# A change to a kernel

A Trainium2 kernel in Tile. Each change is traced through the code before it is run; then its result is given, and at the end why.

## The inputs

From the reference program:

~~~python
D_MODEL = 1024
BATCH = 1
SEQ = 256
DEPTH = 2
GRID_W = 64
CTX_LEN = 256
HEAD_DIM = 64
N_SLOTS = D_MODEL // HEAD_DIM
CONV_CH = D_MODEL // 2
CONV_W = 3
NA_HEADS = N_SLOTS // 2
NA_ROWS = 8
NA_COLS = 16
SWA_HEADS = N_SLOTS // 2
SWA_KV_HEADS = max(1, SWA_HEADS // 4)
SWA_WINDOW = 128
BLOCK = 128
DIFF_HEADS = N_SLOTS // 4
D_FF = 256 * math.ceil(8 * D_MODEL / 3 / 256)
N_EXPERTS = 8
TOP_K = 2
D_FF_EXPERT = D_FF // 2
ROPE_THETA = 10000.0
EPS = 1e-6
NEG = -1e30
N_EVEN = (DEPTH + 1) // 2
N_ODD = DEPTH // 2
NA_W = NA_HEADS * HEAD_DIM
EV_Q = 3 * CONV_CH + NA_W
EV_KV = 2 * NA_W
EV_OUT = CONV_CH + NA_W
C_Q = SWA_HEADS * HEAD_DIM
C_KV = SWA_KV_HEADS * HEAD_DIM
D_QK = DIFF_HEADS * 2 * HEAD_DIM
D_V = DIFF_HEADS * 2 * HEAD_DIM
OD_Q = C_Q + D_QK
OD_KV = 2 * C_KV + D_QK + D_V
OD_OUT = C_Q + D_V
NORM_EPS = 1e-6
D_FF_2 = 2816
CONV_CH_2 = 1024
CONV_WIDTH = 31
SSM_D_INNER = 1024
SSM_HEAD_DIM = 64
SSM_HEADS = SSM_D_INNER // SSM_HEAD_DIM
SSM_GROUPS = 2
def setup_inputs(seed=0):
    out = dict(first_inputs(seed))
    for name, value in second_inputs(seed + 1).items():
        if name != "x":
            out[name + "_2"] = value
    return out
def setup_inputs(seed=0):
    import zlib
    import numpy as np
    out = dict(_drawn_inputs(seed))
    spreads = {}
    factors = {'ev_q_g': 8.0,
     'ev_k_g': 8.0,
     'ev_rpb': 8.0,
     'od_cq_g': 8.0,
     'od_ck_g': 8.0,
     'od_sink': 8.0,
     'od_dq_g': 6.592,
     'od_dk_g': 3.808,
     'od_lam_q1': 2.892,
     'od_lam_k2': 4.086,
     'od_subln_g': 3.364,
     'conv_dw_b_2': 2.708,
     'conv_ln_b_2': 5.211,
     'ssm_conv_b_2': 3.173}
    for name, (base, spread) in spreads.items():
        noise = np.random.default_rng([zlib.crc32(name.encode()), seed]).standard_normal(out[name].shape)
        drawn = base * np.exp(spread * noise) if base else spread * noise
        out[name] = jnp.asarray(drawn.astype(out[name].dtype))
    for name, factor in factors.items():
        out[name] = (out[name] * factor).astype(out[name].dtype)
    return out
~~~

## The kernel

This version passes the check below. Parts that the changes do not touch are left out, as marked.

~~~python
import math
from collections import deque
from contextlib import ExitStack, nullcontext
import numpy as np
import concourse.bass as bass
import concourse.tile as tile
from concourse import mybir
from concourse._compat import with_exitstack
F32 = mybir.dt.float32
F32R = mybir.dt.float32r
I32 = mybir.dt.int32
AF = mybir.ActivationFunctionType
# ... lines 13 to 124 left out
class Net:
    def __init__(self, ctx, tc, ins, out, stop=None):
        self.tc, self.nc, self.I, self.out, self.stop = tc, tc.nc, ins, out, stop
        E = ctx.enter_context
        self.cp = E(tc.tile_pool(name="cst", bufs=1))
# ... lines 130 to 132 left out
        self.a8_p = E(tc.tile_pool(name="a8", bufs=12))
        self.t4_p = E(tc.tile_pool(name="t4", bufs=4))
        self.t2_p = E(tc.tile_pool(name="t2", bufs=8))
        self.s_p = E(tc.tile_pool(name="small", bufs=20))
        self.ps_p = E(tc.tile_pool(name="ps", bufs=8, space=bass.MemoryType.PSUM))
# ... lines 138 to 152 left out
    def a8(self, shape, dt, name):
        return self.a8_p.tile(shape, dt, name=name, tag="a8")
    def t4(self, shape, name, dt=F32):
        return self.t4_p.tile(shape, dt, name=name, tag="t4")
    def t2(self, shape, name, dt=F32):
        return self.t2_p.tile(shape, dt, name=name, tag="t2")
    def sm(self, n, name, dt=F32):
        tag, bufs = ("s8", 20) if n <= 8 else ("s32", 8)
        return self.s_p.tile([128, n], dt, name=name, tag=tag, bufs=bufs)
    def ps(self, shape, name):
        return self.ps_p.tile(shape, F32, name=name, tag="ps")
    def mm(self, out, lhsT, rhs, start=True, stop=True):
        self.nc.tensor.matmul(out, lhsT, rhs, start=start, stop=stop)
    def tr(self, out, in_):
        self.nc.tensor.transpose(out, in_, self.ident)
    def mm3(self, out, a, b, start, stop):
        self.mm(out, a[0], b[0], start, False)
        self.mm(out, a[0], b[1], False, False)
        self.mm(out, a[1], b[0], False, stop)
# ... lines 172 to 179 left out
    def pin(self, **n):
        for kind, k in n.items():
            got = self.pinned[kind][:k]
            while len(got) < k:
                got.append(self.a8([128, 2048], F32 if kind == "r" else F32R, "wx" + kind))
# ... lines 185 to 192 left out
    def unit(self, parts, kt, big=False):
        cols = sum(n for _, n in parts)
        raw = self.a8([128, kt, cols], F32, "wbr") if big else self.wtile("r", [128, kt, cols], F32)
        o = 0
        for ap, n in parts:
            self.nc.sync.dma_start(raw[:, :, o:o + n], ap.rearrange("(k p) c -> p k c", p=128))
            o += n
        return raw
    def halves(self, raw):
        kt, cols = raw.shape[1:]
        h, l = [self.wtile(x, [128, kt, cols], F32R) for x in "hl"]
        step = max(1, 1024 // cols)
        for k in range(0, kt, step):
            ks = slice(k, min(k + step, kt))
            with self.tc.issue_after(self.guard.ins) if self.guard else nullcontext():
                self.split(h[:, ks], l[:, ks], raw[:, ks])
# ... lines 209 to 213 left out
    def rsqrt(self, ss, n, scale, ss0=None):
        v = self.nc.vector
        x = self.sm(n, "rx")
        if ss0 is None:
            v.tensor_scalar(x, ss, scale, EPS, op0=OP.mult, op1=OP.add)
        else:
            x0 = self.sm(1, "rx0")
            v.tensor_scalar(x0, ss0, scale, EPS, op0=OP.mult, op1=OP.add)
            v.tensor_scalar(x, ss, scale, x0, op0=OP.mult, op1=OP.add)
        i = self.sm(n, "ri", I32)
        v.tensor_scalar(i, x.bitcast(I32), 1, None, op0=OP.logical_shift_right)
        y = self.sm(n, "ry")
# ... lines 226 to 228 left out
        else:
            x2 = self.sm(1, "rx2")
            v.tensor_scalar(x2, x, -0.5, None, op0=OP.mult)
            x = x2
        t = self.sm(n, "rt")
# ... lines 234 to 241 left out
    def sumsq(self, src, ss=None):
        ss = self.sm(1, "ssq") if ss is None else ss
# ... lines 244 to 249 left out
    def consts(self):
        nc, I = self.nc, self.I
        self.cm = self.cp.tile([128, C_N], F32, name="cm")
        nc.sync.dma_start(self.cm[:, 0:128], I["k_cm"][:, 0:128])
        self.ident = self.cm[:, C_ID:C_ID + 128]
        self.ones_r = self.cp.tile([128, 128], F32R, name="ones")
        self.ones = self.ones_r.bitcast(F32)
        total = sum(n for rows in VEC_ROWS for _, _, n in rows)
        self.vec = self.cp.tile([128, total], F32, name="vec")
        self.mod = self.cp.tile([128, 48 * 3 + 16], F32, name="mod")
# ... lines 260 to 263 left out
        for rows in VEC_ROWS:
            self.vbase.append(c)
            for name, sel, n in rows:
                self.vcol[(name, sel)] = c
                c += n
    def rows_in(self, rows, t):
        nc, I = self.nc, self.I
        o = 0
        for name, sel, n in rows:
            a = I[name]
            if sel == "h":
                nc.sync.dma_start(t[o:o + 1, 0:64], a)
                nc.sync.dma_start(t[o:o + 1, 64:128], a)
            else:
                if isinstance(sel, int):
                    a = a[sel]
                elif isinstance(sel, tuple):
                    a = a[0][sel[0]:sel[1]]
# ... lines 282 to 288 left out
    def rows_t(self, got, dst):
        t, n = got
        p = self.ps([128, 128], "vps")
        self.nc.tensor.transpose(p[:, :n], t[:n, :], self.ident[:n, :n])
# ... lines 293 to 295 left out
    def v(self, name, sel, k, n=1):
        c = self.vcol[(name, sel)] + k
# ... lines 298 to 301 left out
        per = 512 // nt
# ... lines 303 to 322 left out
    def opnd(self, name, nk=8, nt=256):
        h = self.a8([128, nk, nt], F32R, name + "h")
        l = self.a8([128, nk, nt], F32R, name + "l")
# ... lines 326 to 334 left out
    def swiglu(self, lhs, nff, w1, w2, ntt, done, enter=None, lead=1, tail=2, pre=None, rs=None):
        nc = self.nc
        chunks = [(c, min(256, nff - c)) for c in range(0, nff, 256)]
        nkt, n_ = nff // 128, len(chunks)
        acc, hid, hh, w2u, pairs = {}, {}, {}, {}, {}
        def units(i):
            c0, n = chunks[i]
            return self.wunits(lambda r0, r1: w1(r0, r1, c0, n))
        def first(i, tt, us):
            n = chunks[i][1]
            p = self.ps([128, 2 * n], "gu")
            self.block(p, lhs, tt, us)
            g = self.t2([128, n], "sg")
            if rs is None:
                nc.scalar.activation(g, p[:, 0:n], AF.Silu)
                nc.vector.tensor_mul(g, g, p[:, n:2 * n])
            else:
                nc.scalar.activation(g, p[:, 0:n], AF.Silu, scale=rs[tt])
                nc.vector.scalar_tensor_tensor(g, p[:, n:2 * n], rs[tt], g, op0=OP.mult, op1=OP.mult)
            hid[i, tt] = g
        def turn(i):
            kt = chunks[i][1] // 128
            tp = self.ps([128, kt, ntt * 128], "ht")
            for tt in range(ntt):
                g = hid.pop((i, tt))
                for k in range(kt):
                    self.tr(tp[:, k, tt * 128:(tt + 1) * 128], g[:, k * 128:(k + 1) * 128])
            if ntt == 2:
                if i // 2 not in pairs:
                    pairs[i // 2] = self.a8([128, 2, 2, 2, 256], F32R, "hid")
                h, l = (pairs[i // 2][:, i % 2, j, 0:kt] for j in range(2))
            else:
                h, l = (self.t2([128, kt, 128], "hh", F32R) for j in range(2))
            self.split(h, l, tp)
            hh[i] = (h, l)
        def second(i, tt):
            c0, n = chunks[i]
            kt = n // 128
            if i not in w2u:
                w2u[i] = self.wunit([(w2[c0:c0 + n, :], 1024)], kt)
            h, l = hh[i]
            ts = slice(tt * 128, (tt + 1) * 128)
            for half in range(2):
                if i == 0:
                    acc[tt, half] = self.ps([128, 512], "acc")
                cs = slice(half * 512, half * 512 + 512)
                for k in range(kt):
                    self.mm3(acc[tt, half], (h[:, k, ts], l[:, k, ts]), (w2u[i][0][:, k, cs], w2u[i][1][:, k, cs]),
                             c0 + k == 0, c0 // 128 + k == nkt - 1)
                if c0 + n == nff:
                    done(tt, half, acc[tt, half])
            self.tick()
        us = [pre or units(0)]
        if enter:
            enter(0)
        us += [units(i) for i in range(1, lead)]
        for tt in range(ntt):
            if enter and tt:
                enter(tt)
            for i in range(lead):
                first(i, tt, us[i])
        del us
        for i in range(1, lead):
            turn(i - 1)
        for i in range(lead, n_):
            u = units(i)
            for tt in range(ntt):
                first(i, tt, u)
            turn(i - 1)
            if 2 <= i and i - 2 < n_ - tail:
                for tt in range(ntt):
                    second(i - 2, tt)
        for i in range(max(0, n_ - tail), n_ - 1):
            second(i, 0)
        turn(n_ - 1)
        second(n_ - 1, 0)
        for tt in range(1, ntt):
            for i in range(max(0, n_ - tail), n_):
                second(i, tt)
    def silu_c(self):
        nc, I = self.nc, self.I
        t = self.t2([16, 128], "crow")
        nc.scalar.dma_start(t[0:8, :], I["c"][0].rearrange("(r c) -> r c", c=128))
        nc.scalar.dma_start(t[8:16, :], I["c_ctx"].rearrange("(r c) -> r c", c=128))
        p = self.ps([128, 16], "cps")
# ... lines 420 to 425 stand in the diff
    def ada_raw(self, c, big=True):
        raw = []
        for u in range(2):
            t = self.a8([128, 4, 512], F32, "adw") if big else self.wtile("r", [128, 4, 512], F32)
            self.nc.sync.dma_start(t, self.I["ada_w"][0][u * 512:u * 512 + 512, c * 512:c * 512 + 512].rearrange(
                "(k p) c -> p k c", p=128))
# ... lines 432 to 443 stand in the diff
            self.copy(r, p)
        return r
    def ada_put(self, c, p):
        for s in range(2):
            self.nc.vector.tensor_add(self.mcol(0, s, 0, c * 4, 4), p(s), self.v("ada_b", 0, c * 4, 4))
# ... lines 449 to 455 stand in the diff
            col = self.sc[:, k, s:s + 1]
            if k == 0:
                self.nc.vector.tensor_scalar(a[:, s], w, col, None, op0=OP.mult)
            else:
                self.nc.vector.scalar_tensor_tensor(a[:, s], w, col, a[:, s], op0=OP.mult, op1=OP.add)
    def ada_turn(self, a, streams):
        r = self.sm(8, "adv").rearrange("p (s f) -> p s f", s=2)
        for s in streams:
            p = self.ps([128, 4, 128], "adp")
            for f in range(4):
                self.tr(p[:, f], a[:, s, f * 128:(f + 1) * 128])
            self.nc.vector.tensor_reduce(r[:, s], p, AX.X, OP.add)
        return r
    def ada_cols(self, l, v0, v1, streams, name=None, hold=False):
        nc = self.nc
        w = self.I["ada_w"][l]
        for c in range(2 * v0, 2 * v1):
            a = self.t4([128, 2, 512], "aacc")
            for u in range(2):
                raw = self.unit([(w[u * 512:u * 512 + 512, c * 512:c * 512 + 512], 512)], 4)
                for k in range(4):
                    with self.tc.issue_after(self.scaled.ins) if hold else nullcontext():
                        self.ada_step(a, raw[:, k], u * 4 + k, streams)
                    if k % 2:
                        yield
            p = self.ada_turn(a, streams)
            for s in streams:
                nc.vector.tensor_add(self.mcol(l, s, 0, c * 4, 4), p[:, s], self.v("ada_b", l, c * 4, 4))
            if c == 2 * v1 - 1:
                self.ready.add(name)
            yield
    def fold(self, l, s, n, k=0, kn=8):
        c = self.mcol(l, s, 3 * n + 1, k, kn)
        self.nc.vector.scalar_tensor_tensor(c, c, 1.0, self.v("norm%d_g" % (n + 1), None, l * 8 + k, kn), op0=OP.add, op1=OP.mult)
    def ms(self, l, s, n):
        return (lambda k: self.mcol(l, s, 3 * n + 1, k)), (lambda k: self.mcol(l, s, 3 * n, k))
    def gate(self, l, s, n):
        g = self.t4([128, 1024], "gate")
        def diag(half):
            dh, dl = [self.t2([128, 4, 128], "gdiag", F32R) for _ in range(2)]
            for f in range(4):
                self.split_scaled(dh[:, f], dl[:, f], self.ident, self.mcol(l, s, 3 * n + 2, half * 4 + f))
            def spread():
                p = self.ps([128, 512], "gps")
                for i, d in enumerate((dh, dl)):
                    self.mm(p, self.ones_r, d.rearrange("p a b -> p (a b)"), i == 0, i == 1)
                self.copy(g[:, half * 512:half * 512 + 512], p)
                if half == 0:
                    diag(1)
            self.defer(1, spread)
        diag(0)
        return g
    def attend(self, units, lag=2):
        n = len(units)
        for i in range(n + lag + 1):
            if i < n:
                units[i].s()
            if 0 <= i - lag < n:
                units[i - lag].t()
            if 0 <= i - lag - 1 < n:
                units[i - lag - 1].pv()
            yield
    def transposed(self, e, nkt):
        p = self.ps([128, nkt, 128], "pT")
        for j in range(nkt):
            self.tr(p[:, j], e[:, j * 128:(j + 1) * 128])
        t = self.t2([128, nkt, 128], "pTs")
        self.copy(t, p)
        return t
    def head_rs(self, ps, nh):
        nc = self.nc
        ss = self.sm(nh * len(ps), "hss")
        for i, p in enumerate(ps):
            sq = self.t2([128, nh, 64], "hsq")
            nc.scalar.activation(sq, p.rearrange("p (h d) -> p h d", d=64), AF.Square)
            nc.vector.tensor_reduce(ss[:, i * nh:(i + 1) * nh], sq, AX.X, OP.add)
        rs = self.rsqrt(ss, nh * len(ps), 1.0 / 64)
        return [rs[:, i * nh:(i + 1) * nh] for i in range(len(ps))]
    def head_scaled(self, p, rs, nh, name):
        o = self.t2([128, nh, 64], name)
        self.scaled = self.nc.vector.tensor_mul(o, p.rearrange("p (h d) -> p h d", d=64), rs[:, :, None].to_broadcast([128, nh, 64]))
        return o
    def layer0(self):
        nc, I = self.nc, self.I
        V = nc.vector
        self.consts()
        self.silu_c()
        streams = (I["x"][0], I["ctx"][0])
        raw = {0: self.ada_raw(0, False)}
        xs = []
        for tt in range(4):
            t = self.t4([128, 1024], "xin")
            nc.sync.dma_start(t, streams[tt // 2][tt % 2 * 128:tt % 2 * 128 + 128, :])
            xs.append(t)
        vr = self.a8([128, 3, 128], F32, "vrow")
        w = I["ev_w_in"][0]
        def parts(f):
            return lambda r0, r1: [(w[r0:r1, 1536 + i * 512 + f * 128:1664 + i * 512 + f * 128], 128) for i in range(3)]
        raw[2] = self.ada_raw(2)
        ur = [self.unit(parts(0)(0, 512), 4)]
        rows = [self.rows_in(VEC_ROWS[0], vr[:, 0])]
        raw[1] = self.ada_raw(1)
        raw[3] = self.ada_raw(3)
        nc.sync.dma_start(self.cm[:, 128:C_N], I["k_cm"][:, 128:C_N])
        ur.append(self.unit(parts(0)(512, 1024), 4))
        rows += [self.rows_in(VEC_ROWS[r], vr[:, r]) for r in (1, 2)]
        xT = [self.a8([128, 4, 512], F32, "xT%d" % i) for i in range(2)]
        aT = [self.opnd("a0_%d" % i, 4, 512) for i in range(2)]
        def lhs(k, tt):
            o = aT[k // 4]
            ts = slice(tt * 128, tt * 128 + 128)
            return o[0][:, k % 4, ts], o[1][:, k % 4, ts]
        def modulate(i):
            for s in range(2):
                self.fold(0, s, 0, 4 * i, 4)
            for k in range(4 * i, 4 * i + 4):
                a = self.t2([128, 512], "am")
                for s in range(2):
                    sc, sh = self.ms(0, s, 0)
                    ss = slice(s * 256, s * 256 + 256)
                    if s:
                        V.tensor_scalar(a[:, ss], xT[i][:, k % 4, ss], sc(k), sh(k), op0=OP.mult, op1=OP.add)
                    else:
                        nc.scalar.activation(a[:, ss], xT[i][:, k % 4, ss], AF.Identity, scale=sc(k), bias=sh(k))
                self.split(aT[i][0][:, k % 4], aT[i][1][:, k % 4], a)
        turned = []
        def turn_x(i, tt):
            p = self.ps([128, 4, 128], "xtp")
            for j in range(4):
                self.tr(p[:, j], xs[tt][:, (4 * i + j) * 128:(4 * i + j + 1) * 128])
            ts = slice(tt * 128, (tt + 1) * 128)
            if tt % 2:
                turned.append(nc.scalar.activation(xT[i][:, :, ts], p, AF.Copy))
            else:
                turned.append(V.tensor_copy(xT[i][:, :, ts], p))
        for t in xs:
            rs = self.rms((t[:, 0:512], t[:, 512:1024]))
            V.tensor_scalar(t, t, rs, None, op0=OP.mult)
        r0 = self.ada_rows(raw[0])
        for tt in range(2):
            turn_x(0, tt)
        us = []
        def between():
            for tt in (2, 3):
                turn_x(0, tt)
            us.append(self.halves(ur[0]))
            turned.append(self.split_op)
        r2 = self.ada_rows(raw[2], between, lambda: turned)
        with ExitStack() as s:
            for x in turned:
                s.enter_context(self.tc.issue_after(x.ins))
            self.vec_t(0, rows[0])
# ... lines 608 to 616 stand in the diff
            self.block(p0[tt], lhs, tt, us, last=False)
        first(0)
# ... lines 619 to 629 stand in the diff
        qg = self.cp.tile([128, 1], F32, name="qg")
        V.tensor_scalar(qg, self.v("ev_q_g", "h", 0), 0.125, None, op0=OP.mult)
        kg = self.v("ev_k_g", "h", 0)
        for r in (1, 2):
            self.defer(2 + r, lambda r=r: self.vec_t(r, rows[r]))
        att, ada = Side(0.6), Side(0.25)
        self.sides = [att, ada]
        yT = [self.opnd("y0_%d" % i, 4, 512) for i in range(2)]
        cmask = self.cm[:, None, C_COL:C_COL + 64]
        net = self
        class Lat:
            def __init__(u, g, h, qt):
                u.g, u.h, u.qt = g, h, qt
            def s(u):
                r = slice(64 * u.h, 64 * u.h + 64)
                s = net.ps([128, 512], "S")
                net.mm3(s, [x[r, u.qt * 128:(u.qt + 1) * 128] for x in u.g.q], [x[r, :] for x in u.g.k], True, True)
                mx = net.sm(2, "mx")
                V.tensor_reduce(mx[:, 0:1], s[:, 256:512], AX.X, OP.max)
                V.tensor_tensor_reduce(s[:, 0:256], s[:, 0:256], u.g.bias[:, u.qt, u.h], 1.0, mx[:, 0:1],
                                       OP.add, OP.max, mx[:, 1:2])
                V.tensor_scalar(mx[:, 1:2], mx[:, 1:2], -1.0, None, op0=OP.mult)
                u.e = net.t2([128, 512], "pe")
                nc.scalar.activation(u.e, s, AF.Exp, bias=mx[:, 1:2], accum_out=u.g.den[:, u.qt, u.h:u.h + 1])
            def t(u):
                u.pT = net.transposed(u.e, 4)
            def pv(u):
                o = u.g.out()[:, u.qt, u.h]
                for j in range(4):
                    net.mm(o, u.pT[:, j], u.g.v[:, j, u.h * 64:(u.h + 1) * 64], j == 0, j == 3)
        class Ctx(Lat):
            def s(u):
                r = slice(64 * u.h, 64 * u.h + 64)
                s = net.ps([128, 2, 256], "S")
                for j in range(2):
                    net.mm3(s[:, j], [x[r, (2 + j) * 128:(3 + j) * 128] for x in u.g.q],
                            [x[r, 256:512] for x in u.g.k], True, True)
                mx = net.sm(2, "mx")
                V.tensor_reduce(mx, s, AX.X, OP.max, negate=True)
                u.e = net.t2([128, 512], "pe")
                for j in range(2):
                    nc.scalar.activation(u.e[:, j * 256:(j + 1) * 256], s[:, j], AF.Exp, bias=mx[:, j:j + 1],
                                         accum_out=u.g.den[:, 2 + j, u.h:u.h + 1])
            def pv(u):
                for j in range(2):
                    o = u.g.out()[:, 2 + j, u.h]
                    for i in range(2):
                        net.mm(o, u.pT[:, 2 * j + i], u.g.v[:, 2 + i, u.h * 64:(u.h + 1) * 64], i == 0, i == 1)
        vall = self.a8([128, 4, 512], F32, "v")
        class Group:
            def __init__(g, f):
                g.f, g.o = f, None
                t = net.a8([128, 4, 512], F32R, "qk")
                g.q, g.k = (t[:, 0], t[:, 1]), (t[:, 2], t[:, 3])
                g.v = vall[:, f].rearrange("p (j c) -> p j c", j=4)
            def out(g):
                if g.o is None:
                    g.o = net.ps([128, 4, 2, 64], "oat")
                return g.o
            def run(g):
                f = g.f
                g.bias = net.t4([128, 2, 2, 256], "bias")
                g.den = net.sm(8, "den").rearrange("p (a b) -> p a b", a=4)
                for qt in range(2):
                    for i in range(2):
                        rq = qt * 2 + i
                        nc.sync.dma_start(
                            g.bias[i * 64:(i + 1) * 64, qt].rearrange("p h (r k) -> p h r k", r=4),
                            I["k_rpb"][2 * f:2 * f + 2, :, 3 - rq:7 - rq, :].rearrange("h q r k -> q h r k"))
                b = g.bias.rearrange("p a h (r k) -> p (a h r) k", r=4)
                nc.gpsimd.tensor_add(b, b, cmask.to_broadcast([128, 16, 64]))
                units = [Lat(g, h, qt) for qt in range(2) for h in range(2)] + [Ctx(g, h, 2) for h in range(2)]
                yield from net.attend(units)
                rd = net.sm(8, "rden")
                V.reciprocal(rd, g.den.rearrange("p a b -> p (a b)"))
                y = net.t2([128, 8, 64], "yna")
                V.tensor_mul(y, g.o.rearrange("p a h d -> p (a h) d"), rd[:, :, None].to_broadcast([128, 8, 64]))
                def turn():
                    tp = net.ps([128, 4, 128], "ynt")
                    for qt in range(4):
# ... lines 710 to 713 left out
        for f in range(4):
# ... lines 715 to 717 left out
            for t0 in (0, 2):
# ... lines 719 to 730 left out
                def turn(g=g, t0=t0, ns=ns):
# ... lines 732 to 738 left out
                    if t0:
                        att.tasks.append(g.run())
                        if g.f == 0:
                            ada.tasks.append(self.ada_cols(0, 2, 3, (0, 1), "g1", True))
                            ada.tasks.append(self.ada_cols(0, 3, 5, (0, 1)))
                self.defer(8 if f == 0 else 4, turn)
        att.rate, ada.rate = 1.4, 0.7
        for f in range(4):
            us = self.wunits(lambda r0, r1: [(w[r0:r1, i * 512 + f * 128:i * 512 + f * 128 + 128], 128)
# ... lines 748 to 771 left out
        ada.until(lambda: "g1" in self.ready)
        ada.rate = 0.6
        self.sides = [ada]
        self.res = []
        for s in range(2):
            t = self.a8([128, 2, 1024], F32, "res%d" % s)
            nc.scalar.dma_start(t, streams[s].rearrange("(i p) d -> p i d", p=128))
            self.res.append(t)
        nc.vector.tensor_scalar(self.ones_r, self.ident, 0.0, 1.0, op0=OP.mult, op1=OP.add)
# ... lines 781 to 787 left out
        for half in range(2):
            cs = slice(half * 512, half * 512 + 512)
            us = self.wunits(lambda r0, r1: [(wo[r0:r1, cs], 512)])
# ... lines 791 to 804 left out
        ada.drain()
# ... lines 806 to 808 left out
        def enter(s):
            sc, sh = self.ms(0, s, 1)
            self.to_features([xs[2 * s], xs[2 * s + 1]], sc, sh,
                             lambda k: tuple(o[:, k % 4, s * 256:(s + 1) * 256] for o in aT2[k // 4]))
        self.ffn0(aT2, enter)
    def ffn0(self, aT, enter):
# ... lines 815 to 817 left out
        acc = [self.a8([128, 2, 1024], F32, "facc%d" % s) for s in range(2)]
        ada = Side(0.0)
        self.sides = [ada]
        ada.tasks.append(self.ada_cols(0, 5, 6, (0, 1), "g2"))
        ada.tasks.append(self.ada_cols(1, 0, 2, (0, 1), "a1"))
        ada.tasks.append(self.ada_cols(1, 2, 6, (0,)))
        segs = [(c, min(4, 22 - c)) for c in range(0, 22, 4)]
        hid, g2 = {}, []
        def first(si):
            f0, nf = segs[si]
            hh = self.a8([128, nf, 512], F32R, "hidh")
            hl = self.a8([128, nf, 512], F32R, "hidl")
            hid[si] = (hh, hl)
            for cc in range(0, nf, 2):
                c0 = (f0 + cc) * 128
                us = self.wunits(lambda r0, r1: [(w1[r0:r1, c0:c0 + 256], 256), (w3[r0:r1, c0:c0 + 256], 256)])
                start = si == 0 and cc == 0
                if not start:
                    ada.rate = 1.15
# ... lines 837 to 857 left out
        def prep(s):
            self.fold(1, s, 0)
            sc, sh = self.ms(1, s, 0)
            return Prep(self, lambda tt: self.res[s][:, tt], sc, sh, name="a1%d" % s)
        def second(sis):
            us, ks, last = [], [], len(sis) > 1
            for si in sis:
                f0, nf = segs[si]
                hh, hl = hid.pop(si)
                us += self.wunits(lambda r0, r1: [(w2[f0 * 128 + r0:f0 * 128 + r1, :], 1024)], nf, 2)
                ks += [(hh[:, k], hl[:, k]) for k in range(nf)]
            for tt in range(4):
                ts = slice(tt * 128, tt * 128 + 128)
                for half in range(2):
# ... lines 872 to 877 left out
                    a, r = acc[tt // 2][:, tt % 2, cs], self.res[tt // 2][:, tt % 2, cs]
# ... lines 879 to 893 left out
        for si in range(n):
            if si == n - 2:
                ada.until(lambda: "g2" in self.ready)
                g2.extend(self.gate(0, s, 1) for s in range(2))
            if si == n - 1:
                ada.until(lambda: "a1" in self.ready)
# ... lines 900 to 906 left out
        self.ada = ada
    def tables1(self):
        nc, I = self.nc, self.I
        V = nc.vector
        tab = self.a8([128, 1792], F32, "odtab")
# ... lines 912 to 918 left out
        keep = self.cp.tile([128, 12], F32, name="odk")
# ... lines 920 to 942 left out
    def layer1(self, nxt):
# ... lines 944 to 969 left out
        big = self.a8([128, 2048], F32, "swa")
# ... lines 971 to 973 left out
        att, ada = Side(1.2), self.ada
        ada.rate = 0.5
        self.sides = [att, ada]
        us = self.wunits(lambda r0, r1: [(w[r0:r1, 1024:1280], 256)])
# ... lines 978 to 997 left out
        us = self.wunits(lambda r0, r1: [(w[r0:r1, 0:512], 512)])
# ... lines 999 to 1010 left out
        class Swa:
            def __init__(u, o, den, h, qt):
                u.o, u.den, u.h, u.qt = o, den, h, qt
            def s(u):
# ... lines 1015 to 1017 left out
                net.mm(s, cq[r, h % 4, qt * 128:(qt + 1) * 128], ck[r, :])
                mx = net.sm(3, "mx")
# ... lines 1020 to 1030 left out
            def pv(u):
                g = u.h // 4
                for j in range(4):
                    net.mm(u.o[0][:, u.h], u.pT[:, j], cv[:, j, g * 64:(g + 1) * 64], j == 0, j == 3)
        def swa_run(qt):
            qs = slice(qt * 128, qt * 128 + 128)
            o, den = [None], self.sm(8, "cden")
# ... lines 1038 to 1042 left out
            rd = self.sm(8, "crd")
# ... lines 1044 to 1054 left out
        class Diff:
            def __init__(u, g, qt):
                u.g, u.qt = g, qt
            def s(u):
                g, qs = u.g, slice(u.qt * 128, u.qt * 128 + 128)
                es, den = [], net.sm(4, "dden")
                for i in range(2):
                    r = slice(64 * i, 64 * i + 64)
                    s = net.ps([128, 512], "S")
                    net.mm(s, g.q[r, qs], g.k[r, :])
# ... lines 1065 to 1068 left out
                rd = net.sm(2, "drd")
# ... lines 1070 to 1076 left out
            def pv(u):
                for j in range(4):
                    net.mm(u.g.out()[:, u.qt], u.pT[:, j], u.g.v[:, j], j == 0, j == 3)
        class Group:
            def __init__(g, h):
                g.h, g.o = h, None
                t = net.a8([128, 1280], F32, "dqkv")
# ... lines 1084 to 1089 left out
            def run(g):
# ... lines 1091 to 1094 left out
                ss = net.sm(2, "yss")
# ... lines 1096 to 1107 left out
        for h in range(4):
            g = Group(h)
            us = self.wunits(lambda r0, r1: [(w[r0:r1, c + h * 128:c + h * 128 + 128], 128) for c in (512, 1280, 1792)])
# ... lines 1111 to 1140 left out
        ada.drain()
# ... lines 1142 to 1145 left out
        us, ps = {}, {}
# ... lines 1147 to 1152 left out
        for r in range(2):
            for half in range(2):
                raw = self.unit([(wo[r * 512:r * 512 + 512, half * 512:half * 512 + 512], 512)], 4)
# ... lines 1156 to 1162 left out
                us.setdefault(half, []).append(self.halves(raw))
# ... lines 1164 to 1184 left out
    def moe_start(self):
# ... lines 1186 to 1188 left out
        rw = self.cp.tile([128, 8, 8], F32, name="rw")
        nc.scalar.dma_start(rw, self.I["moe_router"][0].rearrange("(k p) e -> p k e", p=128))
        sc, sh = self.ms(1, 0, 1)
        def shift():
# ... lines 1193 to 1196 left out
            for k in range(8):
                self.mm(p, t[:, k], rw[:, k], k == 0, k == 7)
            mo["rb"] = self.cp.tile([128, 8], F32, name="rb")
            self.nc.vector.tensor_copy(mo["rb"], p)
        def norm(tt):
            if "xh" not in mo:
                mo["xh"] = self.a8([128, 2, 1024], F32R, "mxh")
                mo["xl"] = self.a8([128, 2, 1024], F32R, "mxl")
                mo["xT"] = self.a8([128, 8, 256], F32, "mxT")
                mo["ss"] = self.sm(4, "mss").rearrange("p (a b) -> p a b", a=2)
                route = self.cp.tile([128, 5, 2, 8], F32, name="route")
# ... lines 1208 to 1210 left out
            for k0 in range(0, 8, 4):
# ... lines 1212 to 1214 left out
                for k in range(4):
                    dst = xT[:, k0 + k, tt * 128:(tt + 1) * 128]
                    if k % 2:
                        V.tensor_scalar(dst, p[:, k], sc(k0 + k), None, op0=OP.mult)
                    else:
                        self.copy(dst, p[:, k], sc(k0 + k))
            for half in range(2):
                self.sumsq(h[:, half * 512:half * 512 + 512], mo["ss"][:, half, tt:tt + 1])
        def choose():
            p = self.ps([8, 256], "rl")
            for k in range(8):
                self.mm(p, rw[:, k], mo["xT"][:, k], k == 0, k == 7)
# ... lines 1227 to 1232 left out
            for i in range(2):
                nc.tensor.transpose(p[:, i], lr[:, i * 128:(i + 1) * 128], self.ident[0:8, 0:8])
# ... lines 1235 to 1251 left out
    def moe(self, mo, nxt):
# ... lines 1253 to 1255 left out
        sc, sh = self.ms(1, 0, 1)
        xh, xl = mo["xh"], mo["xl"]
        gates, mask, pos, lg, rank = (mo[n] for n in ("gates", "mask", "pos", "lg", "rank"))
        def weigh():
            s0 = self.sm(16, "s0").rearrange("p (i e) -> p i e", i=2)
            s1 = self.sm(16, "s1").rearrange("p (i e) -> p i e", i=2)
            V.tensor_scalar(s0, rank, 0.0, None, op0=OP.is_equal)
            V.tensor_scalar(s1, rank, 1.0, None, op0=OP.is_equal)
            vv = self.sm(8, "topv")
            scr = self.sm(8, "tscr")
# ... lines 1266 to 1276 left out
        before = self.cm[:, C_BEFORE:C_BEFORE + 128]
        p = self.ps([128, 3, 8], "pos")
        self.mm(p[:, 0], before, mask[:, 0])
        self.mm(p[:, 1], before, mask[:, 1], True, False)
        self.mm(p[:, 1], self.ones, mask[:, 0], False, True)
        self.mm(p[:, 2], self.ones, mask[:, 0], True, False)
        self.mm(p[:, 2], self.ones, mask[:, 1], False, True)
        V.tensor_copy(pos, p[:, 0:2])
        cnt = self.sm(1, "cnt")
        V.tensor_reduce(cnt, p[:, 2], AX.X, OP.max)
        cnti = self.cp.tile([128, 1], I32, name="cnti")
# ... lines 1288 to 1290 left out
        with tc.If(rv > 128):
            weigh()
            self.moe_pass(1, xh, xl, gates, mask, pos, sc, sh, g2)
        self.pin(r=1,h=0,l=0)
        def pre():
            weigh()
            return [self.halves(raw) for raw in raws]
        self.moe_pass(0, xh, xl, gates, mask, pos, sc, sh, g2, pre, nxt)
        self.pin(r=0, h=0, l=0)
    def moe_w1(self, e, r0, r1, c0, n):
        return [(self.I[w][0][e][r0:r1, c0:c0 + n], n) for w in ("moe_w1", "moe_w3")]
    def moe_pass(self, sp, xh, xl, gates, mask, pos, sc, sh, g2, pre=None, nxt=None):
# ... lines 1303 to 1309 left out
        if sp:
            gT0 = self.opnd("mg")
            o0 = [self.a8([128, 2, 1024], F32R, "mo%d" % i) for i in range(2)]
        q = {}
        def gather(pair):
            S = self.t2([128, 2, 256], "S1h", F32R)
            for i in range(2):
                for j in range(2):
                    e = 2 * pair + j
                    pp = pos[:, i, e:e + 1]
                    if sp:
                        pp2 = self.sm(1, "pp2")
                        V.tensor_scalar(pp2, pp, -128.0, None, op0=OP.add)
                        pp = pp2
                    q["sel"] = V.tensor_scalar(S[:, i, j * 128:(j + 1) * 128], iota, pp, mask[:, i, e:e + 1],
# ... lines 1325 to 1328 left out
            gs = self.sm(2, "gslot")
            P[pair] = (gT, ST, gs)
            for k in range(8):
                p = self.ps([128, 256], "mgp")
                n = 0
                for x in (xh, xl):
                    for i in range(2):
                        self.mm(p, x[:, i, k * 128:(k + 1) * 128], S[:, i], n == 0, n == 3)
                        n += 1
                a = self.t2([128, 256], "am")
                nc.scalar.activation(a, p, AF.Identity, scale=sc(k), bias=sh(k))
                self.split(gT[0][:, k], gT[1][:, k], a)
                yield
            for j in range(2):
# ... lines 1343 to 1348 left out
                for i in range(2):
                    self.mm(pg, S[:, i, j * 128:(j + 1) * 128].bitcast(F32), gates[:, i, e:e + 1], i == 0, i == 1)
                V.tensor_copy(gs[:, j:j + 1], pg)
                yield
        def scatter(pair, ST, oh, ol):
            def product(i, half):
                p = self.ps([128, 512], "msc")
                n = 0
                for j in range(2):
                    for x in (oh, ol):
                        self.mm(p, ST[:, j, i * 128:(i + 1) * 128], x[:, j, half * 512:half * 512 + 512], n == 0, n == 3)
# ... lines 1360 to 1381 left out
        if pre:
            with self.tc.issue_after(q["sel"].ins):
# ... lines 1384 to 1387 left out
        for pair in range(4):
            gT, ST, gs = P.pop(pair)
            o = o0 if sp else []
            for j in range(2):
# ... lines 1392 to 1394 left out
                def done(tt, half, p):
                    cs = slice(half * 512, half * 512 + 512)
                    if not o:
                        o.extend(self.a8([128, 2, 1024], F32R, "mo%d" % i) for i in range(2))
                    self.split_scaled(o[0][:, j, cs], o[1][:, j, cs], p, gs[:, j:j + 1])
                self.swiglu(lambda k, tt: tuple(o[:, k, j * 128:(j + 1) * 128] for o in gT), 1408,
                            lambda r0, r1, c0, n: self.moe_w1(e, r0, r1, c0, n), w2[e], 1, done, pre=pre)
# ... lines 1402 to 1409 left out
    def post_norm(self, ps, ss, i, g, half_scale, out=None):
# ... lines 1411 to 1439 left out
    def half_ffn(self, l, j, x, nxt):
        w1, w2 = self.I["ffn_w1_2"][l, j], self.I["ffn_w2_2"][l, j]
        self.swiglu(x.at, 2816, lambda r0, r1, c0, n: [(w1[r0:r1, c0:c0 + n], n), (w1[r0:r1, 2816 + c0:2816 + c0 + n], n)],
                    w2, 2, self.finish(l, (1, 5)[j], 0.5, nxt), x.b, 2, 4, rs=x.rs)
    def ssm(self, x, nxt):
# ... lines 1445 to 1447 left out
        hp = [self.a8([128, 1536], F32, "glu%d" % i) for i in range(2)]
# ... lines 1449 to 1457 left out
        hc = self.a8([128, 8, 256], F32, "hcv")
# ... lines 1459 to 1478 left out
        def taps_pe(f):
            xx = hp[f // 4][:, f % 4]
            p = self.ps([128, 256], "cvq")
            def diags(j0):
                dh = self.t2([128, 4, 128], "cdg")
                for j in range(j0, min(j0 + 4, 31)):
                    c = j * 8 + f
                    self.copy(dh[:, j - j0], self.ident, cw[:, c:c + 1])
# ... lines 1487 to 1489 left out
            for j0 in range(0, 31, 4):
# ... lines 1491 to 1493 left out
                for j in range(j0, min(j0 + 4, 31)):
                    self.mm(p, dh[:, j - j0], xx[:, j:j + 256], j == 0, j == 30)
# ... lines 1496 to 1498 left out
        def glu_units(c):
            return self.wunits(lambda r0, r1: [(w[r0:r1, c * 256:c * 256 + 256], 256),
                                               (w[r0:r1, 1024 + c * 256:1280 + c * 256], 256)])
        half_rs = {}
        def glu(tt, us):
            p = self.ps([128, 512], "pj")
            self.block(p, x.at, tt, us)
            if tt not in half_rs:
                half_rs[tt] = self.sm(1, "hrs")
# ... lines 1508 to 1545 left out
        for tt in range(2):
            nc.tensor.transpose(p[:, tt], dr[:, tt * 128:(tt + 1) * 128], self.ident[0:16, 0:16])
# ... lines 1548 to 1551 left out
        mxz = self.sm(32, "mxz")
        V.tensor_scalar(mxz, dt, 0.0, None, op0=OP.max)
        ab = self.sm(32, "abz")
        V.scalar_tensor_tensor(ab, mxz, -2.0, dt, op0=OP.mult, op1=OP.add)
        nc.scalar.activation(ab, ab, AF.Exp)
        s = self.sm(32, "ssz")
# ... lines 1558 to 1560 left out
        s2 = self.sm(32, "ssz2")
        V.tensor_mul(s2, s, s)
        q = self.sm(32, "sq")
# ... lines 1564 to 1569 left out
        na = self.sm(16, "na")
# ... lines 1571 to 1574 left out
        after = self.cm[:, C_AFTER:C_AFTER + 128]
        def decays():
            p = self.ps([128, 32], "eap")
            self.mm(p[:, 0:16], tri, da[:, 16:32])
            self.mm(p[:, 16:32], after, da[:, 0:16])
            nc.scalar.activation(ea, p, AF.Exp)
        self.defer(4, decays)
        xT = self.a8([128, 8, 256], F32, "xsT")
# ... lines 1583 to 1600 left out
        xdt = self.a8([128, 2, 1024], F32, "xdt")
        y = self.a8([128, 2, 1024], F32, "ssy")
        st = self.t4([128, 2, 512], "st")
        def state():
# ... lines 1605 to 1627 left out
            for g in range(2):
                sp = self.ps([128, 512], "stp")
                self.mm(sp, bt[:, g], xds[g].rearrange("p h d -> p (h d)"))
                self.copy(st[:, g], sp)
                yield
        for c in (2, 0, 1):
            us = self.wunits(lambda r0, r1: [(w[r0:r1, 3072 + c * 512:3584 + c * 512], 512)])
# ... lines 1635 to 1649 left out
        class Quad:
            def __init__(u, c, g, hq, cbm, yp):
                u.c, u.g, u.hq, u.cbm, u.yp = c, g, hq, cbm, yp
            def s(u):
                c, g, hq = u.c, u.g, u.hq
                cs = slice(c * 128, c * 128 + 128)
                if hq == 0:
                    cb = net.ps([128, 128], "cbp")
                    net.mm(cb, bc[:, g, cs], bc[:, 2 + g, cs])
# ... lines 1659 to 1662 left out
                for i in range(4):
                    h = g * 8 + hq * 4 + i
                    net.copy(lt[:, i], after, da[:, c * 16 + h:c * 16 + h + 1])
                    net.mm(sg[:, i], lt[:, i], tri)
                u.m = net.t2([128, 4, 128], "mm")
# ... lines 1668 to 1671 left out
            def pv(u):
# ... lines 1673 to 1677 left out
                for i in range(4):
                    h = g * 8 + hq * 4 + i
                    net.mm(yp[:, hq * 4 + i], u.m[:, i], xdt[:, c, h * 64:(h + 1) * 64])
                if hq:
                    ys = y[:, c, g * 512:g * 512 + 512]
                    V.tensor_add(ys, ys, yp.rearrange("p h d -> p (h d)"))
                    if c:
                        yo = net.ps([128, 8, 64], "yo")
                        net.mm(yo, bc[:, 2 + g, cs], st[:, g])
# ... lines 1687 to 1706 left out
        zz = self.a8([128, 2, 1024], F32, "zz")
        for c in range(2):
            us = self.wunits(lambda r0, r1: [(w[r0:r1, 2048 + c * 512:2560 + c * 512], 512)])
# ... lines 1710 to 1724 left out
        def norm():
            p = self.ps([128, 256], "mu")
            for f in range(8):
                self.mm(p, self.ones, hc[:, f], f == 0, f == 7)
# ... lines 1729 to 1732 left out
            for f in range(8):
# ... lines 1734 to 1736 left out
                self.mm(p, self.ones, sq, f == 0, f == 7)
# ... lines 1738 to 1762 left out
        for half in range(2):
            us = self.wunits(lambda r0, r1: [(wo[1024 + r0:1024 + r1, half * 512:half * 512 + 512], 512)])
# ... lines 1765 to 1771 left out
        us = [self.wunits(lambda r0, r1: [(wo[r0:r1, half * 512:half * 512 + 512], 512)]) for half in range(2)]
# ... lines 1773 to 1777 left out
    def dilated(self, x, nxt):
# ... lines 1779 to 1782 left out
        dl = self.a8([128, 1152], F32, "dlc")
        nc.scalar.dma_start(dl, I["k_dl"])
        yT = self.opnd("yd", 4, 256)
        class Unit:
            def __init__(u, g, h, qt):
                u.g, u.h, u.qt = g, h, qt
            def s(u):
# ... lines 1790 to 1793 left out
                mx = net.sm(1, "dmx")
                slope = float(2.0 ** -(2 * g.f + h + 1))
                off = 0 if qt == 0 else 384
                for gs in ((0, 1, 2),) if qt == 0 else ((0, 1), (2,)):
                    s = net.ps([128, len(gs) * n], "S")
                    for i, b in enumerate(gs):
                        net.mm(s[:, i * n:(i + 1) * n], g.q[r, b, qt * 128:(qt + 1) * 128], g.k[r, b, 0:n])
# ... lines 1801 to 1807 left out
            def pv(u):
                g, h, qt = u.g, u.h, u.qt
                nt = 3 * (qt + 1)
                for j in range(nt):
                    b, kt = j // (qt + 1), j % (qt + 1)
                    net.mm(g.out()[:, qt, h], u.pT[j // 4][:, j % 4], g.v[:, kt, b, h * 64:(h + 1) * 64], j == 0, j == nt - 1)
        class Group:
            def __init__(g, f):
                g.f, g.o = f, None
                t = net.a8([128, 2, 3, 256], F32, "dqk")
                g.q, g.k = t[:, 0], t[:, 1]
                g.v = net.a8([128, 2, 3, 128], F32, "dvv")
# ... lines 1820 to 1823 left out
            def run(g):
                g.den = net.sm(4, "den")
                yield from net.attend([Unit(g, h, qt) for qt in (1, 0) for h in range(2)])
                rd = net.sm(4, "rden")
# ... lines 1828 to 1838 left out
        for f in range(4):
            g = Group(f)
            for part in (1, 0, 2):
                us = self.wunits(lambda r0, r1: [(w[r0:r1, part * 1536 + b * 512 + f * 128:part * 1536 + b * 512 + f * 128 + 128],
# ... lines 1843 to 1926 left out
~~~

## The check

Each version is built for the chip and then run in the instruction-level simulator with its race detector on. The run must end, and the outputs must be finite and agree with the reference within bounds. A version can fail by a data race, a semaphore race, a deadlock, NaN or inf, wrong values, a read of memory that it has not written, or a refusal by the build. The simulator fills memory that was never written with NaN and refuses most reads of bytes that still belong to an earlier tile. Tile gives a tile its slot at its first write; tiles of one tag take their slots in the order in which the code first writes them, while other ready work may be reordered; a deadlock over slots is found when the kernel is built.

## Change 1, to the kernel above

~~~diff
--- before.py
+++ after.py
@@ -420,6 +420,14 @@
         nc.tensor.transpose(p, t, self.ident[0:16, 0:16])
         self.sc = self.cp.tile([128, 8, 2], F32, name="sc")
         nc.scalar.activation(self.sc.rearrange("p k s -> p s k"), p.rearrange("p (s k) -> p s k", s=2), AF.Silu)
+        wide = self.t2([128, 512], "scw")
+        self.scp = wide[:, 0:256].rearrange("p (k s) -> p k s", k=8)
+        nc.gpsimd.memset(wide[:, 0:256], 0.0)
+        nc.gpsimd.tensor_copy(self.scp[:, :, 0:2], self.sc)
+        self.sel = self.sm(2, "sel")
+        nc.gpsimd.tensor_add(self.sel, self.ident[:, 0:2], self.ident[:, 32:34])
+        for j in (64, 96):
+            nc.gpsimd.tensor_add(self.sel, self.sel, self.ident[:, j:j + 2])
     def mcol(self, l, s, v, k=0, n=1):
         c = self.modbase[l, s] + v * 8 + k
         return self.mod[:, c:c + n]
@@ -432,12 +440,13 @@
             raw.append(t)
         return raw
     def ada_rows(self, raw, between=lambda: None, hold=None):
-        p = self.ps([2, 512], "ada")
+        p = self.ps([128, 512], "ada")
         for k in range(8):
             if k == 4:
                 between()
-            self.mm(p, self.sc[:, k, :], raw[k // 4][:, k % 4], k == 0, k == 7)
-        r = self.t2([2, 512], "adr")
+            j = 32 * (k % 4)
+            self.mm(p[j:j + 32], self.scp[:, k], raw[k // 4][:, k % 4], k < 4, k >= 4)
+        r = self.t2([128, 512], "adr")
         with ExitStack() as s:
             for x in hold() if hold else ():
                 s.enter_context(self.tc.issue_after(x.ins))
@@ -449,7 +458,7 @@
     def ada_turn_rows(self, c, r):
         q = self.ps([128, 4, 2], "adq")
         for f in range(4):
-            self.nc.tensor.transpose(q[:, f], r[:, f * 128:(f + 1) * 128], self.ident[0:2, 0:2])
+            self.mm(q[:, f], r[:, f * 128:(f + 1) * 128], self.sel)
         self.ada_put(c, lambda s: q[:, :, s])
     def ada_step(self, a, w, k, streams):
         for s in streams:
@@ -608,9 +617,6 @@
             self.ada_turn_rows(0, r0)
             self.ada_turn_rows(2, r2)
         modulate(0)
-        acc = self.a8([128, 2, 512], F32, "adacc")
-        for k in range(8):
-            self.ada_step(acc, raw[1][k // 4][:, k % 4], k, (0, 1))
         p0 = {}
         def first(tt):
             p0[tt] = self.ps([128, 384], "pj")
@@ -619,11 +625,11 @@
         first(1)
         for tt in range(4):
             turn_x(1, tt)
+        r1 = self.ada_rows(raw[1])
         r3 = self.ada_rows(raw[3])
         first(2)
+        self.ada_turn_rows(1, r1)
         self.ada_turn_rows(3, r3)
-        p = self.ada_turn(acc, (0, 1))
-        self.ada_put(1, lambda s: p[:, s])
         first(3)
         modulate(1)
         us.append(self.halves(ur[1]))
~~~

### Trace

1. The hunks in order.
 - `silu_c`: a t2 tile `scw` [128,512], with `self.scp` as its first 256 columns viewed [128,8,32]. An s8 tile `sel` [128,2]. GpSimd memset, copy and three adds.
 - `ada_rows`: the PSUM tile grows from [2,512] to [128,512]. Each matmul goes to partitions `32*(k%4)`, with start for k<4 and stop for k>=4. `adr` is now [128,512] in t2.
 - `ada_turn_rows`: four transposes become four matmuls of `r` against `self.sel`.
 - `layer0`: the a8 tile `adacc` and its eight `ada_step` calls are removed.
 - `layer0`: `r1 = self.ada_rows(raw[1])` and its turn are added. `ada_turn(acc, ...)` and its `ada_put` are removed.

2. Who writes `scp` before it is read? The memset covers columns 0:256 of `wide`, 8*32 columns. Then `tensor_copy(self.scp[:, :, 0:2], self.sc)` puts [128,8,2] into columns 32k and 32k+1, after the ScalarE Silu wrote `sc`. Columns 256:512 are never written, and `self.scp[:, k]` reaches at most column 255. Both GpSimd instructions work on SBUF with matching partitions, and Tile adds the waits between the two and for PE. Every byte PE reads is written.

3. What does `sel` hold? `ident[:,0:2]` has ones at (0,0) and (1,1). `ident[:,32:34]` adds (32,0) and (33,1), and the loop adds (64,0),(65,1) and (96,0),(97,1). So `sel[p,s]` is 1 exactly where p = 32q+s. Are columns up to 97 of `ident` loaded? The first DMA loads `cm[:, 0:128]`. `ident` starts at C_ID, whose value is not printed; the passing `silu_c` already reads `ident[0:16, 0:16]` before the second load. With `ident` 128 wide and the load cut at exactly 128 columns, the printed structure agrees with C_ID = 0. Nothing printed points to another value.

4. Run the matmul loop.
 - k=0: j=0, lhsT [128,32], rhs `raw[0][:,0]` [128,512], out p[0:32], start.
 - k=3: p[96:128], start.
 - k=4, after `between()`: j=0, rhs `raw[1][:,0]`, start False, stop True, which adds to k=0.
 - k=7: p[96:128], adds to k=3.
 The output is 512 fp32, or 2048 bytes: one bank. K is 128 from partition 0 and M is 32.

5. Do four groups open in one bank destroy each other? The Trainium skill (PSUM) says a first matmul clears bits over the bank times the 32-partition quadrants it writes, and that groups in different quadrants are independent. Each start touches one quadrant, and M=32 fills it with no inactive rows. When k=4 comes, quadrant 0's bits are still set from k=0 and the product accumulates. `between()` transposes into other PSUM tiles, which cannot share the bank while `p` is live. The sums are kept.

6. Is the output position legal, and can the tiles collide? The Trainium skill (TensorE) allows column tiles at 0/32/64/96, taken from the output's start partition, for outputs at 32j:32j+32. All four are exactly that. Different row tiles of one tiling mode must not hit one bank and quadrant together, but every matmul here uses rows 0..127, so these are column tiles on disjoint partitions. The later copy of `p` spans all quadrants and depends on k=4..7. No PSUM conflict follows.

7. Does the copy read all-written memory? Quadrant q receives 32 rows. Rows 32q and 32q+1 are the partial products, and the other thirty come from zero weights times finite `ada_w`, giving 0. So `adr` [128,512] is finite everywhere, with no stale or NaN rows entering the sum.

8. Check `ada_turn_rows`. `self.mm(q[:, f], r[:, f*128:...], self.sel)` has lhsT [128,128] and rhs [128,2], with out [128,2] at columns 2f. The result at (m,s) is the sum over q of r[32q+s, 128f+m]: chunks k=q and k=q+4 for all q, the full eight-chunk product. For f=3 the columns are 384..511 and the output ends at column 8. Each of the four is a closed single matmul, so a later start clears bits but not the data of earlier columns. `q[:, :, s]` is [128,4], which `ada_put` adds to four bias columns. Operands are F32 on both sides, and weights of exactly 1 or 0 do not alter the partials beyond fp32 summation. The value is right.

9. Does chunk 1 land before its reader? `ada_put(1)` writes mod columns 4..7 of v=0, the shift. `modulate(0)` uses k=0..3, served by chunks 0 and 2. `modulate(1)` uses k=4..7 and stands after both new turns. `ada_b` is in `self.vec` since `vec_t(0, rows[0])`, which precedes. `first(2)` reads aT[0] only at this point, with `last=False`. No early read is left by the removed block.

10. Could holding `raw[1]` longer deadlock a8 (12 slots)? First writes: vrow 1, adw six tiles for a total of 7, xT0 8. raw[2] releases after r2, leaving 6. `modulate(0)` writes two aT0 tiles, 8. xT1 in `turn_x(1, ...)` makes 9. Then r1 and r3 free four, leaving 5, and `modulate(1)` makes 7. `adacc` is gone. The peak stays below 12, so the PE matmuls of r1 wait for no slot held behind them.

11. t2 (8 slots) and s8 (20 slots): `scw` stays live until r3's matmuls. Beside it stand r0 and r2 together, later r1 and r3, and short-lived `am` or sumsq scratch, whose lines are partly unseen. `am` is consumed by its own split, and no group needs all eight at once. `scw` at 2048 bytes equals existing t2 tiles such as `am` and `pe`. `sel` takes one s8 slot until the turn of chunk 3, leaving 19 for the rms scratch. No cycle forms.

12. PSUM tag `ps`, 8 banks: p0[0] and p0[1] live, then r1's and r3's `ada` tiles, each freed by its copy; then p0[2], two short `adq` tiles, and p0[3]. That is at most four long-lived plus transients. Fine.

13. Is `ada_step` still valid for other callers? `ada_cols` uses `self.sc`, which remains a constant tile. `ada_turn` is also still defined for it. `self.split_op` and `turned` are read as before, and the `hold` list for r2 is unchanged in engine and content. r1 and r3 pass none.

14. Weighing: the riskiest new access is the set of four interleaved accumulation groups in one bank, closed by the per-quadrant zero region and by `p[j:j+32]` being whole quadrants. The remaining doubt is whether the builder takes a 128x32 fp32 matmul at output partition 96 without an explicit position; the cited rule permits it. The forecast is that the version runs and its outputs agree.

Verdict before the run: it passes the check (chance of passing: 84 in 100).

### Result

The version passed the check. It also gave the right result on a Trainium2 chip.

## Why change 1 passed

A near version was refused by the build:

~~~text
ValueError: Not enough space for pool "small" with 1.625 kb per partition, max_allocated=0 in MemoryType.SB. There was 0.65625 kb per partition left
  Pool allocated at kernel.py:136
  line 1928, in kernel: nc, arrays = build(inputs)
  line 1923, in build: with ExitStack() as ctx:
~~~

From that version to this one:

~~~diff
--- before.py
+++ after.py
@@ -419,9 +419,11 @@
         p = self.ps([128, 16], "cps")
         nc.tensor.transpose(p, t, self.ident[0:16, 0:16])
-        self.scp = self.cp.tile([128, 8, 32], F32, name="sc")
-        nc.gpsimd.memset(self.scp, 0.0)
-        self.sc = self.scp[:, :, 0:2]
+        self.sc = self.cp.tile([128, 8, 2], F32, name="sc")
         nc.scalar.activation(self.sc.rearrange("p k s -> p s k"), p.rearrange("p (s k) -> p s k", s=2), AF.Silu)
-        self.sel = self.cp.tile([128, 2], F32, name="sel")
+        wide = self.t2([128, 512], "scw")
+        self.scp = wide[:, 0:256].rearrange("p (k s) -> p k s", k=8)
+        nc.gpsimd.memset(wide[:, 0:256], 0.0)
+        nc.gpsimd.tensor_copy(self.scp[:, :, 0:2], self.sc)
+        self.sel = self.sm(2, "sel")
         nc.gpsimd.tensor_add(self.sel, self.ident[:, 0:2], self.ident[:, 32:34])
         for j in (64, 96):
~~~

The place that could break first is SBUF space, and every SBUF tile the change adds takes a slot that already exists. `wide = self.t2([128, 512], "scw")` is 2048 bytes in tag `t2`, the size of other `t2` tiles such as `am`. `self.sel = self.sm(2, "sel")` takes one of the 20 `s8` slots. `self.sc` stays at 8*2*4 = 64 bytes in `cp`.

The near version put the padded weights in `cp`: `self.cp.tile([128, 8, 32], F32, name="sc")` is 1024 bytes, 960 more than `sc`. Its `sel` of 8 bytes adds 32 with slot padding, 992 in all. The pool `small` needs 20*32 + 8*128 = 1664 bytes, the message's 1.625 kb. The message leaves 0.65625 kb, or 672 bytes, and 1664 - 672 = 992. The shortfall equals the growth, so the kernel before the change very likely had nothing to spare. The deciding rule, that all SBUF pools open at the same time must fit together, comes from the message.

The values hold by the Trainium skill (PSUM): groups in different quadrants of one bank are independent. `p[j:j + 32]` gives each open group one whole quadrant, and the memset makes the other thirty weight columns zero.

The trace in hindsight. The forecast was right. Steps 5 and 6 decided the values, and step 11 touched the space question with "`scw` at 2048 bytes equals existing t2 tiles". The gap is that step 11 treats slots as a deadlock matter and never says that `cp` must not grow, although 992 extra bytes there are refused. Step 3 inferred C_ID = 0 from an unprinted constant. Step 10 counted `a8` without the printed body of `wtile`, and step 11 left the sumsq scratch partly unseen. The result settles these as far as they could fail this check, and also step 14's doubt about output partition 96: the build took it, and the chip gave the right result.

To carry over. When a change widens a small constant or adds one, check whether the bytes go into a tag of their own, where they add to the total, or fit into an existing tag's slot. For partial sums that share a PSUM bank on trn2, check that no two open groups that both use start share a 32-partition quadrant.
